# A change to a kernel

A Trainium2 kernel in raw Bass. Each change is traced through the code before it is run; then its result is given, and at the end why.

## The inputs

From the reference program:

~~~python
D_MODEL = 1024
BATCH = 1
SEQ = 256
DEPTH = 1
DEC_BATCH = 8
DEC_SEQ = 4
PAST_LEN = 2048
PAGE_SIZE = 128
ML_H = 4
ML_DK = 128
ML_DV = 128
ML_W = ML_H * ML_DV
MLSTM_CHUNK = 64
GD_H = 4
GD_DK = 128
GD_DV = 128
GD_W = GD_H * GD_DV
GD_CONV_CH = 2 * GD_H * GD_DK + GD_W
CONV_W = 4
GDN_CHUNK = 64
XA_H = 4
XA_DH = 128
XA_W = XA_H * XA_DH
MEM_LEN = 256
N_GROUPS = 4
EXPERTS_PER_GROUP = 4
N_EXPERTS = N_GROUPS * EXPERTS_PER_GROUP
TOP_K_IN_GROUP = 2
D_EXPERT = 512
EPS = 1e-6
IN_SIZES = (ML_H * ML_DK, ML_H * ML_DK, ML_W, ML_H, ML_H, ML_W,
            GD_CONV_CH, GD_H, GD_H, GD_W,
            XA_W,
            D_MODEL, D_MODEL, D_MODEL)
N_IN = sum(IN_SIZES)
kernel_name = 'hybrid_mlstm_gdn_memxattn_hmoe_step'
~~~

The reference program's inputs, by name, type and shape:

~~~text
x_prompt: float32 [1, 256, 1024]
x_sample: float32 [8, 4, 1024]
mem_prompt: float32 [1, 256, 1024]
cache_mem_k: float32 [1, 8, 256, 4, 128]
cache_mem_v: float32 [1, 8, 256, 4, 128]
state_mlstm_C: float32 [1, 8, 4, 128, 128]
state_mlstm_n: float32 [1, 8, 4, 128]
state_mlstm_m: float32 [1, 8, 4]
state_gdn_S: float32 [1, 8, 4, 128, 128]
state_gdn_conv: float32 [1, 8, 3, 1536]
norm_mix: float32 [1, 1024]
w_in: float32 [1, 1024, 7696]
b_igate: float32 [1, 4]
b_fgate: float32 [1, 4]
mlstm_norm: float32 [1, 512]
conv_w: float32 [1, 4, 1536]
a_log: float32 [1, 4]
dt_bias: float32 [1, 4]
gdn_norm: float32 [1, 128]
mem_norm: float32 [1, 1024]
w_mem_kv: float32 [1, 1024, 1024]
w_br_mlstm: float32 [1, 512, 1024]
w_br_gdn: float32 [1, 512, 1024]
w_br_xattn: float32 [1, 512, 1024]
w_out: float32 [1, 1024, 1024]
norm_ffn: float32 [1, 1024]
w_router_group: float32 [1, 1024, 4]
b_router_group: float32 [1, 4]
w_router_expert: float32 [1, 1024, 16]
b_router_expert: float32 [1, 16]
w_exp_gate: float32 [1, 16, 1024, 512]
w_exp_up: float32 [1, 16, 1024, 512]
w_exp_down: float32 [1, 16, 512, 1024]
final_norm: float32 [1024]
~~~

## The kernel

This version passes the check below. Parts that the changes do not touch are left out, as marked.

~~~python
from contextlib import ExitStack
import numpy as np
import concourse.bass as bass
from concourse import mybir
F32 = mybir.dt.float32
I32 = mybir.dt.int32
ALU = mybir.AluOpType
ACT = mybir.ActivationFunctionType
AX = mybir.AxisListType
D = 1024
KD = D // 128
SEQ, NB, DS = 256, 8, 4
NS = NB * DS
T = SEQ + NS
TILES = [(0, 128), (128, 128), (SEQ, NS)]
# ... lines 16 to 25 left out
G, EG = 4, 4
E = G * EG
SLOTS = 64
EPS = 1e-6
NEG = -1e30
RING, UNIT = 6, 4096
# ... lines 32 to 35 left out
PASSES = -(-T // SLOTS)
# ... lines 37 to 48 left out
C_BCOL = C_BROW + NB * NS
C_IOTA = C_BCOL + NB
C_TRI = C_IOTA + SLOTS
C_FIRST = C_TRI + 128
C_N = C_FIRST + 3 * EG
C_RST = C_N
C_Z = C_RST + T
C_ALL = C_Z + D
NONE = 4096.0
PASS_STEPS, POOL_TICKS = 13, 15
def constants():
# ... lines 60 to 72 left out
    t[:, C_IOTA:C_IOTA + SLOTS] = np.arange(SLOTS)
# ... lines 74 to 76 left out
    t[:, C_FIRST:C_FIRST + 3 * EG] = np.arange(3 * EG) % EG != 0
    return t
def bc(ap, *shape):
    return ap.to_broadcast(list(shape))
def build(nc, a, out):
# ... lines 82 to 86 left out
    ring = sb("ring", 128, RING, UNIT)
    cst = sb("cst", 128, C_N)
# ... lines 89 to 95 left out
    ident = cst[:, C_ID:C_ID + 128]
    at = [0]
    def tiny(*shape):
        n = int(np.prod(shape[1:]))
        v = small[0:shape[0], at[0]:at[0] + n]
        at[0] += n
        assert at[0] <= SMALL
        if len(shape) == 3:
            v = v.rearrange("p (a b) -> p a b", b=shape[2])
        if len(shape) == 4:
            v = v.rearrange("p (a b c) -> p a b c", b=shape[2], c=shape[3])
        return v
    def place(start, *shape):
        n = int(np.prod(shape[1:]))
        assert start + n <= ARENA, (start, shape)
        v = arena[0:shape[0], start:start + n]
        if len(shape) == 3:
            v = v.rearrange("p (a b) -> p a b", b=shape[2])
        if len(shape) == 4:
            v = v.rearrange("p (a b c) -> p a b c", b=shape[2], c=shape[3])
        return v, start + n
    NV = 3 * KD + H + 1 + NB * H
    vecT = tiny(128, NV)
    tailT = tiny(128, NCT, HIST * (NB + 1))
    V_MIX, V_MEM, V_ML, V_GD, V_FFN = 0, KD, 2 * KD, 2 * KD + H, 2 * KD + H + 1
    V_N0 = V_FFN + KD
    cwT = tiny(128, NCT, NB * HIST + CW)
    ss = tiny(128, 5)
    rstd = tiny(128, 5)
    gffn = tiny(128, KD)
    bias4 = tiny(H, 5)
    brb = tiny(128, 20)
    m0 = tiny(H, NB)
    dec = tiny(128, H, NCH)
    gl = tiny(128, H, NCH)
    cols = tiny(128, 3, 8, H)
    hs4 = tiny(128, 12, H)
    nst = tiny(128, NB * H + H)
    rst = tiny(128, 3)
    negmax = tiny(128, H)
    psumx = tiny(128, H)
# ... lines 137 to 144 left out
    def bank_of(name):
        return PS[:, uses[name][0], :]
# ... lines 147 to 150 left out
    def dstep(ins):
        steps["dve"] += 1
        ins.then_inc(dve_step, 1)
        nc.vector.wait_ge(dve_step, steps["dve"])
# ... lines 155 to 158 left out
    S = {}
    def sg(name):
        if name not in S:
            S[name] = sem(name)
        return S[name]
# ... lines 164 to 168 left out
    def spare(start, *shape):
        n = int(np.prod(shape[1:]))
        assert start + n <= (RING - RING0) * UNIT
# ... lines 172 to 180 left out
    xin, p = place(5828, 128, 5, D)
    memT, p = place(p, 128, KD, MEM)
    junk, p = place(p, 128, D)
# ... lines 184 to 219 left out
    Cs, _ = spare((RING - RING0) * UNIT - H * NB * DA, 128, H, NB, DA)
    qwm, _ = place(M0 + NB * DA, 128, H, NB, NS)
    tails, _ = place(M0, HIST * (NB + 1), CCH)
    mixed, p = place(B0, 128, 2, D)
# ... lines 224 to 251 left out
    dG, p = place(M0, 128, W)
    Ak = [dG, gtmp]
    AT, p = place(p, 128, W)
    Tm, p = place(p, 128, W)
    Um, p = place(p, 128, W)
    Xm, p = place(p, 128, W)
    vn, p = place(p, 128, W)
    Sp, p = place(p, 128, W)
    nwm, p = place(p, 128, H, NB, NS)
    qdm, q = place(B1, 128, H, NB, NS)
    Ss, vnb = [None] * 4, [None] * 2
    vnb[0] = brT[2][:, :, :].rearrange("p a b -> p (a b)")[0:NS, 0:NB * DH].rearrange("p (b v) -> p b v", b=NB)
    kds = cst[0:NS, C_SEL:C_SEL + W]
    vns = cst[0:NS, C_LVL + 256:C_LVL + 256 + W]
    Ss[0], q = spare(S0_, 128, NB, DH)
    Ss[1], q = spare(q, 128, NB, DH)
    Ss[2], q = spare(0, 128, NB, DH)
    Ss[3], q = spare(q, 128, NB, DH)
    vnb[1], q = spare(q, NS, NB, DH)
    x2, p = place(ARENA - 3 * D, 128, 3, D)
    sid = ctx.enter_context(nc.sbuf_tensor("sid", [128, 6], mybir.dt.uint32))
    xrows = nc.dram_tensor("moe_in", (E * SLOTS, D), F32, kind="Internal").ap()
    zrows = nc.dram_tensor("moe_out", (E * SLOTS, D), F32, kind="Internal").ap()
    hT_flat = hT[:, :, :].rearrange("p a b -> p (a b)")
    PAIR_STEP = B1
    h2p, p = place(B0, 128, 3, D)
    assert p <= PAIR_STEP
    x2T = hT[:, :, :]
    hg, p = place(M0, 128, KD, 4 * SLOTS)
    assert PAIR_STEP + UNIT <= M0 and p <= ARENA - 3 * D
    xg0, p = place(UNIT, 128, D)
    assert p <= B0
    xg = [xg0, hT_flat[:, 0:D]]
    gat = ring[:, 0:2, :].rearrange("p a b -> p (a b)")[:, 0:6 * D].rearrange("p (t k n) -> p t k n", t=3, k=2)
    gfin = cst[:, C_LVL + 512:C_LVL + 512 + D]
    assert C_LVL + 512 + D <= C_BCOL
    outp = [hT_flat[:, D:2 * D], brT[2][:, :, :].rearrange("p a b -> p (a b)")[:, 0:D]]
    actb = brT[0][:, :, :].rearrange("p a b -> p (a b)")[:, 512:1024].rearrange("p (a b) -> p a b", a=2)
    actT = [brT[0][:, :, :].rearrange("p a b -> p (a b)")[:, 256 * j:256 * j + 256] for j in range(2)]
    actT += [cst[:, C_LVL + 256 * j:C_LVL + 256 * j + 256] for j in range(2)]
    OUT_ORDER = ((0, 0), (0, 1), (2, 0), (2, 1), (1, 0), (1, 1))
    LAST_ORDER = (2, 0, 1)
    route = brT[1][:, :, :].rearrange("p a b -> p (a b)")
    sel = route[:, 0:6 * E].rearrange("p (t k e) -> p t k e", t=3, k=2)
# ... lines 296 to 301 stand in the diff
    oh2 = tiny(128, 3, 4)
# ... lines 303 to 309 stand in the diff
    scrap = tiny(1, NSCRAP)
    tick = tiny(1, 1)
    oh3 = tiny(128, 3, 4)
    le12 = tiny(128, 12)
    R0, R1, R2 = (brT[j][0:H] for j in range(3))
    ROW_I, ROW_F, ROW_A, ROW_B = (R0[:, j, :] for j in range(4))
    ROW_Z, ROW_E = R1[:, 0:2, :], R1[:, 2:4, :]
    ROW_RS, ROW_W, ROW_IW = (R1[:, j, :] for j in range(3))
    ROW_M, ROW_BC, ROW_G, ROW_KD = (R2[:, j, :] for j in range(4))
    ROW_RL = ROW_BC
    STK = [brT[1][:, 0, :], brT[2][:, 2, :]]
    (_, STK_W, STK_IW, STK_EN), (_, STK_B, STK_EG, STK_KD) = ([x[32 * q:32 * q + H] for q in range(4)] for x in STK)
    blk = brT[0][2 * 32:2 * 32 + H, 0, 0:2 * H * NCH].rearrange("p (j h c) -> p j h c", j=2, h=H)
    def forms(t):
        if t < 2:
            return qTt, kTt, qwTt, dT, sT
        return [sform[:, j, :] for j in range(5)]
    w_in = a["w_in"][0]
    def cols_of(w, c):
        return w[:, c:c + 512].rearrange("(c p) n -> p c n", p=128)
    units = []
    units.append(("kvK", cols_of(a["w_mem_kv"][0], 0)))
    units.append(("kvV", cols_of(a["w_mem_kv"][0], W)))
    for name, o in (("q", O_Q), ("k", O_K), ("v", O_V), ("mo", O_MO), ("g0", O_GQKV), ("g1", O_GQKV + W),
                    ("g2", O_GQKV + 2 * W), ("xq", O_XQ), ("gout", O_GOUT)):
        units.append((name, cols_of(w_in, o)))
    for kind, j, n in (("br", 0, 0), ("gate", 0, 0), ("gate", 0, 1), ("gate", 2, 0), ("br", 2, 0), ("gate", 2, 1),
                       ("gate", 1, 0), ("gate", 1, 1), ("br", 1, 0)):
        if kind == "br":
            w = a[("w_br_mlstm", "w_br_gdn", "w_br_xattn")[j]][0]
            units.append((("br", j), w.rearrange("(c p) n -> p c n", p=128)))
        else:
            units.append((("gate", j, n), cols_of(w_in, O_GATE + j * D + n * 512)))
    for n in range(2):
        units.append((("out", n), cols_of(a["w_out"][0], n * 512)))
    NU = len(units)
    unit_no = {name: n for n, (name, _) in enumerate(units)}
    unit_last = {}
    def unit_ready(name):
        n = unit_no[name]
        return ring_full[n % RING0], 16 * (n // RING0 + 1)
    def unit(name):
        return ring[:, unit_no[name] % RING0, :]
    GROUP = [("xT", j, (5, 6, 7, 5)[j]) for j in range(4)] + [("gu", e, e % 2) for e in range(4)]
# ... lines 354 to 369 left out
    def gunits(s_):
        if s_ < RING:
            return ring[:, s_:s_ + 2, :]
        return arena[:, 0:2 * PAIR_STEP].rearrange("p (a b) -> p a b", a=2)[:, :, 0:UNIT]
    def gunit(kind, e, g):
        s_ = gslot(kind, e, g)
        return ring[:, s_, :] if s_ < RING else arena[:, (s_ - RING) * PAIR_STEP:(s_ - RING) * PAIR_STEP + UNIT]
    def pair_rows(rows, pr_, g):
        r = SLOTS * (EG * g + 2 * pr_)
        return rows[r:r + 2 * SLOTS, :]
# ... lines 380 to 383 left out
        before = slot_before[s_] // RING0 + 1
# ... lines 385 to 391 left out
    def gtaken(kind, j, p, g):
        b, n = g_order(kind, j, p, g)
        return free[b], n
# ... lines 395 to 397 left out
    def gbank(kind, j):
        return PS[:, g_uses[(kind, j)][0], :]
    def gfull(kind, j):
        return full[g_uses[(kind, j)][0]]
# ... lines 402 to 409 left out
    def _(pe):
# ... lines 411 to 416 left out
        def turn_rows(j, banks):
            n = NS if j == 2 else 128
            for hf, b in enumerate(banks):
                o = use(("xT", j, hf), b)
# ... lines 421 to 452 left out
        pe.wait_ge(*taken(("xT", 4, 1)))
# ... lines 454 to 468 left out
        for hf in range(2):
# ... lines 470 to 481 left out
        pe.wait_ge(*taken(("xT", 2, 1)))
# ... lines 483 to 489 left out
        for u, name in enumerate(("q", "k", "v", "mo")):
# ... lines 491 to 493 left out
        for j, (name, b) in enumerate((("cols", 7), ("dec", 6))):
            o = use(name, b)
            for t, (t0, n) in enumerate(TILES):
# ... lines 497 to 503 left out
        def masked_rows(name, b, row, t):
            t0, n = TILES[t]
            neg = cst[0:n, C_NEGS:C_NEGS + n] if t == 2 else cst[0:n, C_NEGP:C_NEGP + n]
            o = use(name, b)
            pe.matmul(o[0:n, 0:H * n].rearrange("p (h l) -> p h l", h=H), ident[0:n, 0:n],
                      bc(neg.unsqueeze(1), n, H, n), start=True, stop=False)
            for h in range(H):
                ins = pe.matmul(o[0:n, h * n:(h + 1) * n], cst[0:H, C_SEL + 128 * h:C_SEL + 128 * h + n],
# ... lines 512 to 540 left out
        for t, (t0, n) in enumerate(TILES):
# ... lines 542 to 584 left out
            else:
# ... lines 586 to 595 left out
                for h in range(H):
                    pe.wait_ge(sg("vblk"), h + 1)
                    for g, (b0, b1) in enumerate(((0, 3), (3, 6), (6, 8))):
# ... lines 599 to 641 left out
        for t, (t0, n) in enumerate(TILES):
# ... lines 643 to 659 left out
        so = use("ss", 6)
# ... lines 661 to 707 left out
        def merge_part(j, nn, t, x):
# ... lines 709 to 714 left out
            wb_ = lambda k: unit(("br", j))[:, D * k + 512 * nn:D * k + 512 * nn + 512]
# ... lines 716 to 759 left out
        for t, (t0, n) in enumerate(TILES):
# ... lines 761 to 919 left out
                ins = pe.transpose(o[:, c * n:(c + 1) * n], x2[0:n, t, 512 * hf + 128 * c:512 * hf + 128 * c + 128],
                                   ident[0:n, 0:n])
            ins.then_inc(full[6 + hf], 1)
        def logits(t):
            t0, n = TILES[t]
            for k in range(KD):
                if k % 4 == 0:
                    pe.wait_ge(*taken(("x2T", t, k // 4)))
                ins = pe.matmul(lg[0:n, 20 * t:20 * t + 20], x2T[:, k, t0:t0 + n], wr[:, k, :],
                                start=(k == 0), stop=(k == KD - 1))
            return ins
        def keep_busy(n):
            pe.wait_ge(free[3], count[3])
            for _ in range(n):
                pe.matmul(PS[:, 3, :], ident, cst[:, 0:512], start=True, stop=True)
        turn_mixed(0, 1)
        project_out(0, 0)
        turn_mixed(1, 1)
        turn_mixed(2, 1)
        project_out(0, 1)
        project_out(2, 0)
        project_out(2, 1)
        turn_x2(0, 0)
        turn_x2(0, 1)
        project_out(1, 0)
        turn_x2(2, 0)
        turn_x2(2, 1)
        pe.wait_ge(sg("wr_in"), 32)
        lg = use("lg", 1)
        logits(0)
        project_out(1, 1)
        turn_x2(1, 0)
        logits(2)
        turn_x2(1, 1)
        logits(1).then_inc(full[1], 1)
        keep_busy(4)
        pe.wait_ge(sg("msk"), 1)
        pe.wait_ge(sg("ones"), 1)
        o = use("rank", 2)
        for t, (t0, n) in enumerate(TILES):
            for u in range(t + 1):
                ins = pe.matmul(o[0:n, E * t:E * t + E],
                                cst[0:n, C_TRI:C_TRI + n] if u == t else ones[:, 0:n],
                                msk[0:TILES[u][1], u, :], start=(u == 0), stop=(u == t))
# ... lines 964 to 974 stand in the diff
                for c in range(4):
                    ins = pe.transpose(o[:, 128 * c:128 * c + 128],
                                       xg[pr_][:, 512 * hf + 128 * c:512 * hf + 128 * c + 128], ident)
                ins.then_inc(gfull("xT", 2 * pr_ + hf), 1)
# ... lines 979 to 987 stand in the diff
                    turn_act(0, p, g)
                    turn_act(1, p, g)
                if e == 3 and g < G - 1:
                    turn_slots(1, p, g + 1)
            turn_act(2, p, g)
            down(0, p, g)
            turn_act(3, p, g)
            down(1, p, g)
        def gate_up(e, p, g):
            pe.wait_ge(*gready("g", e, p, g))
            pe.wait_ge(*gready("u", e, p, g))
            pe.wait_ge(*gtaken("gu", e, p, g))
            o = gbank("gu", e)
            w = gunits(gslot("g", e, g))
            for k in range(KD):
                if e % 2 == 0 and k % 4 == 0:
                    pe.wait_ge(*moved("xT", e + k // 4, p, g))
                for hf in range(2):
                    ins = pe.matmul(o[64 * hf:64 * hf + 64, :], hg[:, k, 64 * e:64 * e + 64],
                                    w[:, :, 512 * k + 256 * hf:512 * k + 256 * hf + 256],
                                    start=(k == 0), stop=(k == KD - 1))
            ins.then_inc(gfull("gu", e), 1)
        def turn_act(e, p, g):
            pe.wait_ge(sg("act"), (4 * p + g) * 4 + (e + 1))
            pe.wait_ge(*gtaken("aT", e, p, g))
            o = gbank("aT", e)
            for c in range(2):
                ins = pe.transpose(o[:, 128 * c:128 * c + 128], actb[:, e % 2, 128 * c:128 * c + 128], ident)
            ins.then_inc(gfull("aT", e), 1)
        def down(pr_, p, g):
            for e in (2 * pr_, 2 * pr_ + 1):
                pe.wait_ge(*moved("aT", e, p, g))
            for nn in range(2):
                if (g, pr_, nn) == (G - 1, 1, 0):
                    pe.wait_ge(sg("d_half"), 32 * (p + 1))
                else:
                    for x in range(2):
                        pe.wait_ge(*gready("d", 2 * pr_ + x, p, g))
                pe.wait_ge(*gtaken("dn", 2 * pr_ + nn, p, g))
                o = gbank("dn", 2 * pr_ + nn)
                for c in range(4):
                    hf, cc = c // 2, c % 2
                    for x in range(2):
                        w = gunit("d", 2 * pr_ + x, g)[:, D * c + 512 * nn:D * c + 512 * nn + 512]
# ... lines 1032 to 1034 left out
                ins.then_inc(gfull("dn", 2 * pr_ + nn), 1)
# ... lines 1036 to 1039 left out
        with pe.If(most > SLOTS):
# ... lines 1041 to 1044 left out
    def _(sp):
# ... lines 1046 to 1058 left out
        for k in range(0, KD, 2):
            sp.dma_start(unit("kvK")[:, 512 * k:512 * k + 1024].rearrange("p (c n) -> p c n", c=2),
                         units[0][1][:, k:k + 2, :]).then_inc(ring_full[0] if k == 6 else sg(f"kvK{k // 2}"), 16)
        for j, (t0, n) in enumerate(TILES):
            x = a["x_prompt"][0, t0:t0 + n, :] if j < 2 else a["x_sample"].rearrange("b s d -> (b s) d")
            sp.dma_start(xin[0:n, j, :], x).then_inc(sg(f"xin{j}"), 16)
        load_unit(1, *units[1])
        sp.dma_start(cst[:, C_NEGP:C_N], a["table"][:, C_NEGP:C_N]).then_inc(sg("cst_in"), 16)
        sp.dma_start(wg[:, :, 0:8], w_in[:, O_IF:O_IF + 8].rearrange("(c p) n -> p c n", p=128)) \
            .then_inc(sg("wg_in"), 16)
        sp.dma_start(wg[:, :, 8:16], w_in[:, O_GAB:O_GAB + 8].rearrange("(c p) n -> p c n", p=128)) \
            .then_inc(sg("wg_in"), 16)
        zrow = a["table"][:, C_Z:C_Z + D].unsqueeze(1)
        def last_reader(q, p):
            g, j = divmod(q, 6)
            kind, e = G_PAIRS[j]
            return gfilled("gu", e, p, g) if kind == "gu" else gfilled("dn", 2 * e + 1, p, g)
        def load_pair(q, p):
            first = isinstance(p, int)
            g, j = divmod(q, 6)
            kind, e = G_PAIRS[j]
            s_ = PAIR_SLOTS[q % NPAIR]
            if q >= NPAIR:
                sp.wait_ge(*last_reader(q - NPAIR, p))
            elif not first:
                sp.wait_ge(*last_reader(q - NPAIR + 6 * G, p - 1))
            elif s_ == 4:
                sp.wait_ge(sg("Ss_out"), 16 * H)
            elif s_ == 6:
                sp.wait_ge(*filled(("hbT", 2)))
                sp.wait_ge(sg("kv_out"), 32)
            else:
                for x in (s_, s_ + 1):
                    sp.wait_ge(*filled(unit_last[units[slot_before[x]][0]]))
            for kd_, ex in ((("g", e), ("u", e)) if kind == "gu" else (("d", 2 * e), ("d", 2 * e + 1))):
                w = a[{"g": "w_exp_gate", "u": "w_exp_up", "d": "w_exp_down"}[kd_]][0, EG * g + ex]
                if kd_ == "d":
                    src = w.rearrange("(c p) n -> p c n", p=128)
                else:
                    src = w.rearrange("(p c) n -> p c n", p=128)
                dst = gunit(kd_, ex, g).rearrange("p (c n) -> p c n", c=4 if kd_ == "d" else 8)
                if q == 6 * G - 1:
                    sp.dma_start(dst[:, :, 0:512], src[:, :, 0:512]).then_inc(sg("d_half"), 16)
                else:
# ... lines 1103 to 1109 stand in the diff
                    src = a["w_exp_down"][0, EG * g + ex].rearrange("(c p) n -> p c n", p=128)
                    dst = gunit("d", ex, g).rearrange("p (c n) -> p c n", c=4)
                    sp.dma_start(dst[:, :, 512:1024], src[:, :, 512:1024]) \
                        .then_inc(ring_full[gslot("d", ex, g)], 16)
        def load_pairs(p):
            for q in range(1 if isinstance(p, int) else 0, 6 * G):
                load_pair(q, p)
            for nn in range(2):
                sp.wait_ge(*moved("dn", 2 + nn, p, G - 1))
                sp.dma_start(pair_rows(zrows, 1, G - 1)[:, 512 * nn:512 * nn + 512],
                             outp[1][:, 512 * nn:512 * nn + 512]).then_inc(sg("z_last"), 16)
        for n, (name, src) in enumerate(units[2:], 2):
            if n == NU - 1:
                load_pair(0, 0)
            if n >= RING0:
                sp.wait_ge(*filled(unit_last[units[n - RING0][0]]))
            load_unit(n, name, src)
            if unit_no["gout"] <= n < unit_no["gout"] + 2:
                r = 512 * (n - unit_no["gout"])
                sp.dma_start(xrows[r:r + 512, :].rearrange("(p c) n -> p c n", p=128), bc(zrow, 128, 4, D)) \
                    .then_inc(sg("zeroed"), 16)
        load_pairs(0)
        sp.wait_ge(sg("flag"), 1)
        most = sp.value_load(flag[0:1, 0:1], min_val=0, max_val=T)
        with sp.If(most > SLOTS):
            with sp.Fori(1, PASSES) as p:
                sp.wait_ge(sg("added"), p)
                load_pairs(p)
        for i, t in enumerate(LAST_ORDER):
            t0, n = TILES[t]
            y = out["y_prompt"][0, t0:t0 + n, :] if t < 2 else out["y_sample"].rearrange("b s d -> (b s) d")
            sp.wait_ge(sg("y"), i + 1)
            sp.dma_start(y, x2[0:n, t, :]).then_inc(sg("y_out"), 16)
        sp.wait_ge(sg("y_out"), 48)
    @block.gpsimd
    def _(pool):
        small_in = sg("small_in")
        for dst, src in ((bias4[:, 0:1], a["b_igate"][0]), (bias4[:, 1:2], a["b_fgate"][0]),
                         (bias4[:, 2:3], a["dt_bias"][0]), (bias4[:, 3:4], a["a_log"][0])):
            pool.dma_start(dst, src.rearrange("(n a) -> n a", a=1)).then_inc(small_in, 16)
        pool.dma_start(brb[:, 0:G], a["b_router_group"][0].partition_broadcast(128)).then_inc(small_in, 16)
        pool.dma_start(brb[:, G:20], a["b_router_expert"][0].partition_broadcast(128)).then_inc(small_in, 16)
        pool.dma_start(rset, a["table"][0:H, C_RST:C_RST + T]).then_inc(small_in, 16)
        pool.dma_start(m0, a["state_mlstm_m"][0].rearrange("b h -> h b"), allow_slow_non_contiguous=True) \
# ... lines 1154 to 1206 left out
            pool.wait_ge(sg("V_read"), b - 3)
            pool.dma_start(Vb[b % 4], a["cache_mem_v"][0, b].rearrange("(c p) h d -> p c (h d)", p=128)) \
                .then_inc(sg(f"Vb{b % 4}"), 16)
        pool.wait_ge(*filled("hcs"))
        for h in range(H):
            if h == 2:
                pool.wait_ge(*filled(("raw", 2, 2)))
            pool.dma_start(Ss[h], a["state_gdn_S"][0, :, h].rearrange("b k v -> k b v")) \
                .then_inc(sg(f"Ss_in{h}"), 16)
        pool.wait_ge(sg("Spout"), 1)
        pool.dma_start(out["S_p"][0, 0].rearrange("h k v -> k h v"),
                       Sp.rearrange("p (h v) -> p h v", h=H)).then_inc(sg("Sp_out"), 16)
        pool.wait_ge(sg("Sp_out"), 16)
        pool.wait_ge(*filled(("hbT", 2)))
        for t, (t0, n) in enumerate(TILES):
            x = a["x_prompt"][0, t0:t0 + n, :] if t < 2 else a["x_sample"].rearrange("b s d -> (b s) d")
            pool.dma_start(x2[0:n, t, :], x).then_inc(sg("x2_in"), 16)
        for h in range(H):
            pool.wait_ge(sg("Ssd"), h + 1)
            pool.dma_start(out["S_s"][0, :, h].rearrange("b k v -> k b v"), Ss[h]).then_inc(sg("Ss_out"), 16)
        pool.dma_start(gfin, a["final_norm"].partition_broadcast(128)).then_inc(sg("gfin_in"), 16)
        ticks = [0]
        def waited(p):
            if not isinstance(p, int):
                pool.wait_ge(sg("tick"), POOL_TICKS * (p - 1) + (ticks[0] + 1))
                pool.tensor_tensor(tick, ident[0:1, 0:1], ident[0:1, 0:1], ALU.mult).then_inc(sg("tick"), 1)
                ticks[0] += 1
        def scatter_rows():
            for t, (t0, n) in enumerate(TILES):
                for k in range(2):
                    pool.indirect_dma_start(xrows, bass.IndirectOffsetOnAxis(sid[0:n, 2 * t + k:2 * t + k + 1], 0),
                                            h2p[0:n, t, :], None, bounds_check=E * SLOTS - 1, oob_is_err=False) \
                        .then_inc(sg("x_out"), 16)
        def gather_rows(signal):
            for t in LAST_ORDER:
                n = TILES[t][1]
                for k in range(2):
                    pool.indirect_dma_start(gat[0:n, t, k, :], None, zrows,
                                            bass.IndirectOffsetOnAxis(sid[0:n, 2 * t + k:2 * t + k + 1], 0),
                                            bounds_check=E * SLOTS - 1, oob_is_err=False) \
                        .then_inc(sg(f"{signal}{t}"), 16)
        def read_slots(pr_, p, g):
            waited(p)
# ... lines 1250 to 1255 stand in the diff
            for pr_ in range(2):
                if g + 2 < G:
                    pool.wait_ge(*gfilled("xT", 2 * pr_ + 1, p, g + 1))
                    read_slots(pr_, p, g + 2)
            for pr_ in range(2):
                if (g, pr_) == (G - 1, 1):
                    continue
                for nn in range(2):
                    pool.wait_ge(*moved("dn", 2 * pr_ + nn, p, g))
                waited(p)
                pool.dma_start(pair_rows(zrows, pr_, g), outp[pr_]).then_inc(sg(f"z_out{pr_}"), 16)
            if g == G - 1:
                for pr_ in range(2):
                    pool.wait_ge(sg(f"z_out{pr_}"), Z_SIGNALS[pr_] * (p + 1))
                pool.wait_ge(sg("z_last"), 32 * (p + 1))
                waited(p)
        pool.memset(tick, 0.0).then_inc(sg("tick"), 1)
        pool.wait_ge(sg("zeroed"), 32)
        pool.wait_ge(sg("h2p"), 3)
        pool.wait_ge(sg("sid"), 1)
        scatter_rows()
        for g in range(G):
            slots_group(0, g)
        pool.wait_ge(sg("flag"), 1)
        most = pool.value_load(flag[0:1, 0:1], min_val=0, max_val=T)
        with pool.If(most > SLOTS):
            with pool.Fori(1, PASSES) as p:
                gather_rows("gat")
                pool.wait_ge(sg("sid"), p + 1)
                waited(p)
                scatter_rows()
                for g in range(G):
                    slots_group(p, g)
                assert ticks[0] == POOL_TICKS
        gather_rows("last")
        for s, n in (("Ss_out", 16 * H), ("kv_out", 32), ("memk_out", 32), ("m_out", 32), ("n_out", 32), ("tail_out", 32),
                     ("gfin_in", 16), ("wr_in", 32)):
            pool.wait_ge(sg(s), n)
    @block.scalar
    def _(act):
        def run(o, i, f, **kw):
            return act.activation(o, i, f, **kw)
        act.preload_act_table_set("natural_log_exp_and_others")
        for i, j in enumerate((3, 4, 0, 1, 2)):
# ... lines 1300 to 1302 left out
            astep(run(rstd[0:n, j:j + 1], ss[0:n, j:j + 1], ACT.Ln, scale=1.0 / D, bias=EPS))
# ... lines 1304 to 1325 left out
        for hf in range(2):
# ... lines 1327 to 1333 left out
        run(ROW_E, ROW_E, ACT.Ln, bias=1.0).then_inc(sg("rowL"), 1)
        for t, (t0, n) in enumerate(TILES):
            rows_out("q", t, q_t, 1.0)
        for t, (t0, n) in enumerate(TILES):
            rows_out("k", t, k_t, QSCALE)
        act.wait_ge(sg("rowX"), 1)
        run(STK_EN, ROW_M, ACT.Exp, scale=-1.0)
# ... lines 1341 to 1345 left out
        for t, (t0, n) in enumerate(TILES):
# ... lines 1347 to 1356 left out
        for t, (t0, n) in enumerate(TILES):
# ... lines 1358 to 1407 left out
        for t, (t0, n) in enumerate(TILES):
# ... lines 1409 to 1414 left out
        for t, (t0, n) in enumerate(TILES):
# ... lines 1416 to 1468 left out
        for t, (t0, n) in enumerate(TILES):
# ... lines 1470 to 1519 left out
        for nn in range(2):
            for t, (t0, n) in enumerate(TILES):
# ... lines 1522 to 1525 left out
        def rms_x2(t, n, where):
            astep(run(where[0:n, :], x2[0:n, t, :], ACT.Square, accum_out=rst[0:n, t:t + 1]))
            astep(run(rst[0:n, t:t + 1], rst[0:n, t:t + 1], ACT.Ln, scale=1.0 / D, bias=EPS))
            run(rst[0:n, t:t + 1], rst[0:n, t:t + 1], ACT.Exp, scale=-0.5).then_inc(sg("rst"), 1)
        act.preload_act_table_set("natural_log_exp_and_others")
        for i, t in enumerate((0, 2, 1)):
# ... lines 1532 to 1534 left out
            rms_x2(t, n, xg[0])
            act.wait_ge(sg("rst"), i + 1)
            act.mul(h2p[0:n, t, :].rearrange("p (c f) -> p f c", c=KD), x2[0:n, t, :].rearrange("p (f c) -> p f c", c=KD),
                    rst[0:n, t:t + 1]).then_inc(sg("h2p"), 1)
# ... lines 1539 to 1543 left out
        def group(p, g):
            it = 4 * p + g
            def half_sigmoid(e):
                act.wait_ge(*gfilled("gu", e, p, g))
                act.wait_ge(sg("ea_free"), it * 4 + (e + 1))
                run(ea[:, e % 2, :], gbank("gu", e)[:, 0:256], ACT.Tanh, scale=0.5).then_inc(sg("ea"), 1)
            def act_out(e):
                act.wait_ge(*gfilled("aT", e, p, g))
                if g or not isinstance(p, int):
                    act.wait_ge(*gfilled("dn", 2 * (e // 2) + 1, p, g - 1))
                run(actT[e], gbank("aT", e)[:, 0:256], ACT.Copy).then_inc(gfree("aT", e), 1)
            def down_out(pr_):
                act.wait_ge(*gfilled("dn", 2 * pr_, p, g))
                if g or not isinstance(p, int):
                    act.wait_ge(*z_written(pr_, p, g))
                run(outp[pr_][:, 0:512], gbank("dn", 2 * pr_), ACT.Copy).then_inc(gfree("dn", 2 * pr_), 1)
# ... lines 1560 to 1572 left out
        with act.If(most > SLOTS):
# ... lines 1574 to 1577 left out
        for i, t in enumerate(LAST_ORDER):
            act.wait_ge(sg("x3"), i + 1)
            rms_x2(t, TILES[t][1], xg[0])
    @block.vector
    def _(dve):
        tt, ts, stt = dve.tensor_tensor, dve.tensor_scalar, dve.scalar_tensor_tensor
# ... lines 1584 to 1591 left out
        for j in (3, 4, 0, 1, 2):
            n = NS if j == 2 else 128
            if j == 0:
                for i, (_, m) in enumerate(TILES):
                    dve.wait_ge(sg("rstd"), i + 1)
                    ts(xin[0:m, i, :], xin[0:m, i, :], rstd[0:m, i:i + 1], None, ALU.mult).then_inc(sg("x_norm"), 1)
            for hf in range(2):
# ... lines 1599 to 1601 left out
                dve.wait_ge(*filled(("xT", j, hf)))
                tt(dst, bank_of(("xT", j, hf))[:, 0:4 * n].rearrange("p (c l) -> p c l", c=4),
                   bc(vecT[:, g0:g0 + 4].unsqueeze(2), 128, 4, n), ALU.mult).then_inc(freed(("xT", j, hf)), 1)
# ... lines 1605 to 1611 left out
        ts(ROW_Z[:, 0, :], gt[32:32 + H, 0:T], bias4[:, 1:2], None, ALU.add)
        dstep(ts(ROW_Z[:, 1, :], gt[64:64 + H, 0:T], bias4[:, 2:3], None, ALU.add))
        stt(ROW_E, ROW_Z, -1.0, ROW_Z, ALU.mult, ALU.min).then_inc(sg("rowZ"), 1)
        dstep(ts(ROW_I, gt[0:H, 0:T], bias4[:, 0:1], None, ALU.add))
        dve.wait_ge(sg("rowB"), 1)
        dstep(ts(ROW_B, ROW_B, 1.0, None, ALU.add))
# ... lines 1618 to 1621 left out
        dstep(ts(ROW_A, ROW_A, bias4[:, 4:5], -1.0, ALU.mult, ALU.mult))
# ... lines 1623 to 1637 left out
        for part, c, n in ((chunks_of, nch, L), (steps_of, NB, DS)):
            rl, rs, g, m = part(ROW_RL), part(ROW_RS), part(ROW_G), part(ROW_M)
            tt(part(ROW_W), rs, bc(rl[:, :, n - 1:n], H, c, n), ALU.add)
            tt(part(ROW_KD), bc(g[:, :, n - 1:n], H, c, n), g, ALU.subtract)
            if c == nch:
                tt(part(ROW_IW)[:, 1:, :], rl[:, 1:, :], bc(m[:, 0:c - 1, n - 1:n], H, c - 1, n), ALU.add)
                cp(part(ROW_IW)[:, 0, :], rl[:, 0, :])
            else:
                ins = tt(part(ROW_IW), rl, bc(m0.unsqueeze(2), H, c, n), ALU.add)
        ins.then_inc(sg("rowX"), 1)
        dve.wait_ge(sg("x_norm"), 3)
        for t, (t0, n) in enumerate(TILES):
# ... lines 1650 to 1659 left out
        idh = ident[64:64 + H, 64:64 + H].unsqueeze(2)
        for j, r in enumerate((STK_IW, STK_EG)):
            for c0, x in ((0, r[:, L - 1:SEQ:L]), (SEQ // L, r[:, SEQ + DS - 1:T:DS])):
                n = x.shape[1]
                ins = tt(blk[:, j, :, c0:c0 + n], bc(x.unsqueeze(1), H, H, n), bc(idh, H, H, n), ALU.mult)
        ins.then_inc(sg("blk"), 1)
        for t, (t0, n) in enumerate(TILES):
            dve.wait_ge(*taken(("mo", t)))
            dstep(ts(mo[0:n, t, :], mo[0:n, t, :], 0.5, 0.5, ALU.mult, ALU.add))
# ... lines 1669 to 1675 left out
        for t, (t0, n) in enumerate(TILES):
            for j, name in enumerate(("cols", "dec")):
# ... lines 1678 to 1682 left out
        for t, (t0, n) in enumerate(TILES):
            ins = ts(cols[0:n, t, COL_G, :], cols[0:n, t, COL_G, :], -1.0, None, ALU.mult)
# ... lines 1685 to 1690 left out
        def spread(c, t, n, width=DH):
            return bc(cols[0:n, t, c, :].unsqueeze(2), n, H, width)
# ... lines 1693 to 1708 left out
        for t, (t0, n) in enumerate(TILES):
# ... lines 1710 to 1743 left out
            else:
# ... lines 1745 to 1748 left out
                tt(qwm, bc(qwx.rearrange("p (h l) -> p h l", h=H).unsqueeze(2), 128, H, NB, n),
                   bc(cst[:, C_BROW:C_BROW + NB * n].rearrange("p (b l) -> p b l", b=NB).unsqueeze(1),
                      128, H, NB, n), ALU.mult).then_inc(sg("qwm"), 1)
                def masked_values(h):
                    if h >= 2:
                        dve.wait_ge(*filled(("Cs", h - 2, 2)))
                    tt(vblk[h % 2], bc(v_a[0:n, t, h * DA:(h + 1) * DA].unsqueeze(1), n, NB, DA),
                       bc(cst[0:n, C_BCOL:C_BCOL + NB].unsqueeze(2), n, NB, DA), ALU.mult) \
                        .then_inc(sg("vblk"), 1)
                masked_values(0)
                for h in range(H):
                    if h < H - 1:
                        masked_values(h + 1)
                    for g, (b0, b1) in enumerate(((0, 3), (3, 6), (6, 8))):
# ... lines 1763 to 1794 left out
            dstep(tt(heads(num[0:n, :]), heads(num[0:n, :]), bc(hs4[0:n, 5, :].unsqueeze(2), n, H, DH), ALU.mult))
            tt(num[0:n, :], num[0:n, :], mo[0:n, t, :], ALU.mult).then_inc(sg("ha"), 1)
            dve.wait_ge(*filled(("haT", t)))
            tt(brT[0][:, :, t0:t0 + n], bank_of(("haT", t))[:, 0:H * n].rearrange("p (h l) -> p h l", h=H),
               bc(vecT[:, V_ML:V_ML + H].unsqueeze(2), 128, H, n), ALU.mult).then_inc(freed(("haT", t)), 1)
# ... lines 1800 to 1820 left out
        def silu(g):
# ... lines 1822 to 1824 left out
            dstep(ts(e, e, 0.5, 0.5, ALU.mult, ALU.add))
# ... lines 1826 to 1828 left out
        tt(qm.rearrange("p h (b l) -> p h b l", b=NB), bc(xqT[:, :, SEQ:T].unsqueeze(2), 128, H, NB, NS),
           bc(cst[:, C_BROW:C_BROW + NB * NS].rearrange("p (b l) -> p b l", b=NB).unsqueeze(1),
# ... lines 1831 to 1839 left out
        for i in range(2):
# ... lines 1841 to 1848 left out
            tt(pr, pr, bc(psumx.unsqueeze(2), 128, H, MEM), ALU.mult).then_inc(sg("pr"), 1)
# ... lines 1850 to 1865 left out
        ts(pr[:, 0, :], pr[:, 0, :], psumx[:, 0:1], None, ALU.mult).then_inc(sg("pr"), 1)
        dve.wait_ge(*filled("spT"))
        for m in range(2):
            ins = tt(spT[:, m, :].rearrange("p (b h l) -> p b h l", b=NB, h=H),
                     bc(bank_of("spT")[:, 128 * m:128 * m + 128].rearrange("p (h l) -> p h l", h=H).unsqueeze(1),
                        128, NB, H, NS),
                     bc(cst[:, C_BROW:C_BROW + NB * NS].rearrange("p (b l) -> p b l", b=NB).unsqueeze(2),
# ... lines 1873 to 1904 left out
        def masked_values(h):
            if h >= 2:
                dve.wait_ge(*filled(("So2", h - 2, 1)))
            tt(vnb[h % 2], bc(vns[:, 128 * h:128 * h + 128].unsqueeze(1), NS, NB, DH),
               bc(cst[0:NS, C_BCOL:C_BCOL + NB].unsqueeze(2), NS, NB, DH), ALU.mult).then_inc(sg("vnb"), 1)
# ... lines 1910 to 1920 left out
        for t, (t0, n) in enumerate(TILES):
# ... lines 1922 to 1929 left out
            wide = lambda x: bc(x.unsqueeze(2), n, H, DH)
# ... lines 1931 to 1933 left out
            dstep(ts(s4(2), s4(2), QSCALE, None, ALU.mult))
# ... lines 1935 to 1963 left out
            idb = bc(ident[0:n, 0:n].unsqueeze(1), n, H, n)
            nl = 2 if t == 2 else LEVELS
            def between(lev):
                mk_ = cst[0:n, C_LVL + 128 * lev:C_LVL + 128 * lev + n]
                tt(blocks(Ak[lev % 2]), blocks(AT), bc(mk_.unsqueeze(1), n, H, n), ALU.mult) \
# ... lines 1969 to 2008 left out
            else:
                dve.wait_ge(*taken(("wT", t)))
                brow = bc(cst[:, C_BROW:C_BROW + NB * n].rearrange("p (b l) -> p b l", b=NB).unsqueeze(1),
                          128, H, NB, n)
                for dst, src in ((qdm, qdT), (nwm, kbT)):
                    ins = tt(dst, bc(src[:, 0:H * n].rearrange("p (h l) -> p h l", h=H).unsqueeze(2), 128, H, NB, n),
# ... lines 2015 to 2028 left out
            ts(brT[1][:, :, t0:t0 + n], bank_of(("hbT", t))[:, 0:H * n].rearrange("p (h l) -> p h l", h=H),
# ... lines 2030 to 2032 left out
        def mixed_out(t, hf):
            t0, n = TILES[t]
            dve.wait_ge(*filled(("mixT", t, hf)))
            ts(mixT[:, 4 * hf:4 * hf + 4, t0:t0 + n],
# ... lines 2037 to 2062 left out
        def x2T_out(t, hf):
            t0, n = TILES[t]
            dve.wait_ge(*filled(("x2T", t, hf)))
            tt(x2T[:, 4 * hf:4 * hf + 4, t0:t0 + n],
               bank_of(("x2T", t, hf))[:, 0:4 * n].rearrange("p (c l) -> p c l", c=4),
               bc(vecT[:, V_FFN + 4 * hf:V_FFN + 4 * hf + 4].unsqueeze(2), 128, 4, n), ALU.mult) \
# ... lines 2069 to 2082 left out
        for t, (t0, n) in enumerate(TILES):
# ... lines 2084 to 2086 left out
        dve.wait_ge(*taken("lg"))
        first = cst[:, C_FIRST:C_FIRST + 3 * EG]
        flat = lambda x: x.rearrange("p t e -> p (t e)")
        w4 = lambda x: bc(x.unsqueeze(2), 128, 3, 4)
        def best(o, x, m):
            dstep(dve.tensor_reduce(m, x, AX.X, ALU.max))
            dstep(tt(oh2, x, w4(m), ALU.is_equal))
            dstep(dve.tensor_tensor_scan(le12, first, flat(oh2), 0.0, ALU.mult, ALU.add))
            dstep(stt(flat(o), le12, 1.0, flat(oh2), ALU.is_equal, ALU.mult))
        best(oh, LG[:, :, 0:G], rt1[:, 0, :])
        tt(rtmp, LG[:, :, 0:G], w4(rt1[:, 0, :]), ALU.subtract).then_inc(sg("lge"), 1)
        le = LG[:, :, G:20].rearrange("p t (g e) -> p t g e", g=G)
        lesel = rkm[:, :, 0:4]
        by_group = lambda x: x.rearrange("p t (g e) -> p t g e", g=G)
        chosen = bc(oh.unsqueeze(3), 128, 3, G, EG)
        dstep(tt(by_group(le4), le, chosen, ALU.mult))
        dstep(dve.tensor_reduce(lesel, le4.rearrange("p t (g e) -> p t e g", g=G), AX.X, ALU.add))
        best(oh1, lesel, rt1[:, 1, :])
        dstep(stt(lesel, oh1, NEG, lesel, ALU.mult, ALU.add))
        best(oh3, lesel, rt1[:, 2, :])
        tt(rt1[:, 4, :], rt1[:, 2, :], rt1[:, 1, :], ALU.subtract).then_inc(sg("top"), 1)
        dstep(tt(oh2, oh1, oh3, ALU.add))
        tt(by_group(msk), bc(oh2.unsqueeze(2), 128, 3, G, EG), chosen, ALU.mult).then_inc(sg("msk"), 1)
        for k, o in enumerate((oh1, oh3)):
            ins = tt(sel[:, :, k, :].rearrange("p t (g e) -> p t g e", g=G), bc(o.unsqueeze(2), 128, 3, G, EG), chosen,
                     ALU.mult)
        dstep(ins)
        dstep(tt(prod, sel, bc(cst[:, C_IOTA:C_IOTA + E].unsqueeze(1).unsqueeze(1), 128, 3, 2, E), ALU.mult))
        dstep(dve.tensor_reduce(slot0, prod.rearrange("p t k e -> p (t k) e"), AX.X, ALU.add))
        dstep(ts(slot0, slot0, float(SLOTS), None, ALU.mult))
        dstep(dve.memset(rkm, 0.0))
        def slot_ids(p, step):
            step(ts(past, rank2, float(SLOTS), NONE, ALU.is_ge, ALU.mult))
            if not isinstance(p, int):
                step(ts(sidf, rank2, 0.0, NONE, ALU.is_lt, ALU.mult))
                step(tt(past, past, sidf, ALU.add))
            step(tt(sidf, rank2, slot0, ALU.add))
            tt(sid[:, :], sidf, past, ALU.add).then_inc(sg("sid"), 1)
        def pass_weights(step):
            for k in range(2):
                ins = ts(w_in_pass.rearrange("p (t k) -> p k t", k=2)[:, k, :],
                         past.rearrange("p (t k) -> p k t", k=2)[:, k, :], 0.0, None, ALU.is_equal)
            step(ins)
            for k in range(2):
# ... lines 2131 to 2137 stand in the diff
        dstep(tt(prod, bc(rkm.unsqueeze(2), 128, 3, 2, E), sel, ALU.mult))
        dstep(dve.tensor_reduce(rank2, prod.rearrange("p t k e -> p (t k) e"), AX.X, ALU.add))
        slot_ids(0, dstep)
        dstep(dve.tensor_reduce(rt1[0:1, 11, 0:1], bank_of("rank")[0:1, 3 * E:4 * E], AX.X, ALU.max))
        cp(flag[0:1, 0:1], rt1[0:1, 11, 0:1]).then_inc(sg("flag"), 1)
        mark(freed("rank"), 1)
        dve.wait_ge(sg("lge_r"), 1)
        dstep(dve.tensor_reduce(rt1[:, 3, :], rtmp, AX.X, ALU.add))
        dstep(dve.reciprocal(rt1[:, 3, :], rt1[:, 3, :]))
        dve.wait_ge(sg("top_r"), 1)
        dstep(ts(rt1[:, 6, :], rt1[:, 5, :], 1.0, None, ALU.add))
        dstep(dve.reciprocal(rt1[:, 6, :], rt1[:, 6, :]))
        dstep(tt(rt1[:, 6, :], rt1[:, 6, :], rt1[:, 3, :], ALU.mult))
        dstep(tt(rt1[:, 7, :], rt1[:, 6, :], rt1[:, 5, :], ALU.mult))
        pass_weights(dstep)
        mark(sg("ea_free"), 2)
        def add_rows(t, signal, p, step):
            n = TILES[t][1]
            dve.wait_ge(sg(f"{signal}{t}"), 32 * p)
            xx = x2[0:n, t, :]
            step(stt(xx, gat[0:n, t, 0, :], w_in_pass[0:n, 2 * t:2 * t + 1], xx, ALU.mult, ALU.add))
            ins = stt(xx, gat[0:n, t, 1, :], w_in_pass[0:n, 2 * t + 1:2 * t + 2], xx, ALU.mult, ALU.add)
            if signal == "last":
                ins.then_inc(sg("x3"), 1)
            else:
                step(ins)
        def slots_out(pr_, p, g):
            for hf in range(2):
                j = 2 * pr_ + hf
                dve.wait_ge(*gfilled("xT", j, p, g))
                tt(hg[:, 4 * hf:4 * hf + 4, 128 * pr_:128 * pr_ + 128], gbank("xT", j).rearrange("p (c l) -> p c l", c=4),
                   bc(gffn[:, 4 * hf:4 * hf + 4].unsqueeze(2), 128, 4, 128), ALU.mult).then_inc(gfree("xT", j), 1)
        def group(p, g):
            it = 4 * p + g
            if g == 0:
                slots_out(0, p, 0)
                slots_out(1, p, 0)
            for e in range(EG):
                ee, ab = ea[:, e % 2, :], actb[:, e % 2, :]
                dve.wait_ge(sg("ea"), it * 4 + (e + 1))
                stt(ee, ee, 1.0, gbank("gu", e)[:, 0:256], ALU.add, ALU.mult).then_inc(sg("silu"), 1)
                dve.wait_ge(sg("silu"), it * 4 + (e + 1))
                if e >= 2:
                    dve.wait_ge(*gfilled("aT", e - 2, p, g))
                stt(ab, ee, 0.5, gbank("gu", e)[:, 256:512], ALU.mult, ALU.mult).then_inc(sg("act"), 1)
# ... lines 2183 to 2187 left out
            for pr_ in range(2):
                dve.wait_ge(*gfilled("dn", 2 * pr_ + 1, p, g))
                if g or not isinstance(p, int):
                    dve.wait_ge(*z_written(pr_, p, g))
                cp(outp[pr_][:, 512:1024], gbank("dn", 2 * pr_ + 1)).then_inc(gfree("dn", 2 * pr_ + 1), 1)
# ... lines 2193 to 2196 left out
        with dve.If(most > SLOTS):
            with dve.Fori(1, PASSES) as p:
# ... lines 2199 to 2206 left out
                pass_step(ts(rank2, rank2, -float(SLOTS), None, ALU.add))
# ... lines 2208 to 2225 left out
_OUTS = [("y_prompt", (1, SEQ, D)), ("y_sample", (NB, DS, D)),
# ... lines 2227 to 2247 left out
~~~

## The check

Each version is built for the chip and then run in the instruction-level simulator with its race detector on. The run must end, and the outputs must be finite and agree with the reference within bounds. A version can fail by a data race, a semaphore race, a deadlock, NaN or inf, wrong values, a read of memory that it has not written, or a refusal by the build. The simulator fills memory that was never written with NaN and refuses most reads of bytes that still belong to an earlier tile.

## Change 1, to the kernel above

~~~diff
--- before.py
+++ after.py
@@ -296,6 +296,9 @@
     prod = route[:, 6 * E:12 * E].rearrange("p (t k e) -> p t k e", t=3, k=2)
     slot0, rank2, past, sidf, w_in_pass = (route[:, 12 * E + 8 * j:12 * E + 8 * j + 6] for j in range(5))
     ea = route[:, 256:768].rearrange("p (a b) -> p a b", a=2)
+    FIRST_PAIRS = 2
+    pick = [route[:, 768:768 + 6 * SLOTS].rearrange("p (t n) -> p t n", t=3),
+            place(UNIT + D, 128, 3, 2 * SLOTS)[0]][0:FIRST_PAIRS]
     LG = tiny(128, 3, 20)
     oh = tiny(128, 3, 4)
     oh1 = tiny(128, 3, 4)
@@ -303,7 +306,8 @@
     rtmp = tiny(128, 3, 4)
     rt1 = tiny(128, 12, 3)
     msk = tiny(128, 3, E)
-    cmb = tiny(128, 3, E)
+    not_in = tiny(128, 3, EG)[:, :, 0:2 * FIRST_PAIRS]
+    first_rank = tiny(128, 3, EG)[:, :, 0:2 * FIRST_PAIRS]
     rkm = tiny(128, 3, E)
     le4 = tiny(128, 3, E)
     wr = tiny(128, KD, 20)
@@ -964,11 +968,27 @@
         for u, (t0, n) in enumerate(TILES):
             ins = pe.matmul(o[0:1, 3 * E:4 * E], ones[0:n, 0:1], msk[0:n, u, :], start=(u == 0), stop=(u == 2))
         ins.then_inc(full[2], 1)
-        keep_busy(12)
+        keep_busy(3)
         for b in range(8):
             g_base[b] = count[b]
+        def pick_rows(pr_):
+            pe.wait_ge(sg("h2p"), 3)
+            pe.wait_ge(sg("pick"), pr_ + 1)
+            for hf in range(2):
+                pe.wait_ge(*gtaken("xT", 2 * pr_ + hf, 0, 0))
+                o = gbank("xT", 2 * pr_ + hf)
+                for c in range(4):
+                    for t, (t0, n) in enumerate(TILES):
+                        ins = pe.matmul(o[:, 128 * c:128 * c + 128],
+                                        h2p[0:n, t, 512 * hf + 128 * c:512 * hf + 128 * c + 128],
+                                        pick[pr_][0:n, t, :], start=(t == 0), stop=(t == 2))
+                ins.then_inc(gfull("xT", 2 * pr_ + hf), 1)
         def turn_slots(pr_, p, g):
-            pe.wait_ge(*((sg(f"xg{pr_}"), 16 * (3 * p + g)) if g else (sg(f"xf{pr_}"), 16 * (p + 1))))
+            if g == 0 and isinstance(p, int) and pr_ < FIRST_PAIRS:
+                pick_rows(pr_)
+                return
+            pe.wait_ge(*((sg(f"xg{pr_}"), 16 * (3 * p + g)) if g else
+                         (sg(f"xf{pr_}"), 16 * (p + (pr_ >= FIRST_PAIRS)))))
             for hf in range(2):
                 pe.wait_ge(*gtaken("xT", 2 * pr_ + hf, p, g))
                 o = gbank("xT", 2 * pr_ + hf)
@@ -979,9 +999,10 @@
         def group(p, g):
             if g == 0:
                 turn_slots(0, p, 0)
-                turn_slots(1, p, 0)
             for e in range(EG):
                 gate_up(e, p, g)
+                if e == 0 and g == 0:
+                    turn_slots(1, p, 0)
                 if e == 1 and g < G - 1:
                     turn_slots(0, p, g + 1)
                 if e == 2:
@@ -1103,7 +1124,7 @@
                     sp.dma_start(dst, src).then_inc(ring_full[gslot(kd_, ex, g)], 16)
             if q == NPAIR - 1:
                 sp.wait_ge(sg("x_out"), 96 * (p + 1))
-                for pr_ in range(2):
+                for pr_ in range(FIRST_PAIRS if first else 0, 2):
                     sp.dma_start(xg[pr_], pair_rows(xrows, pr_, 0)).then_inc(sg(f"xf{pr_}"), 16)
             if q == 6 * G - 1:
                 for ex in (2, 3):
@@ -1250,6 +1271,7 @@
             pool.dma_start(xg[pr_], pair_rows(xrows, pr_, g)).then_inc(sg(f"xg{pr_}"), 16)
         def slots_group(p, g):
             if g == 0:
+                pool.wait_ge(sg("x_out"), 96 * (p + 1))
                 for pr_ in range(2):
                     pool.wait_ge(*gfilled("xT", 2 * pr_ + 1, p, 0))
                     read_slots(pr_, p, 1)
@@ -2131,7 +2153,17 @@
                 ins = tt(w_in_pass.rearrange("p (t k) -> p k t", k=2)[:, k, :],
                          w_in_pass.rearrange("p (t k) -> p k t", k=2)[:, k, :], rt1[:, 6 + k, :], ALU.mult)
             step(ins)
+        dstep(dve.memset(first_rank, 0.0))
+        dstep(ts(not_in, msk[:, :, 0:2 * FIRST_PAIRS], 0.0, NONE, ALU.is_equal, ALU.mult))
         dve.wait_ge(*filled("rank"))
+        for t, (t0, n) in enumerate(TILES):
+            ins = tt(first_rank[0:n, t, :], bank_of("rank")[0:n, E * t:E * t + 2 * FIRST_PAIRS], not_in[0:n, t, :], ALU.add)
+        dstep(ins)
+        for pr_ in range(FIRST_PAIRS):
+            tt(pick[pr_].rearrange("p t (e j) -> p t e j", e=2),
+               bc(cst[:, C_IOTA:C_IOTA + SLOTS].unsqueeze(1).unsqueeze(1), 128, 3, 2, SLOTS),
+               bc(first_rank[:, :, 2 * pr_:2 * pr_ + 2].unsqueeze(3), 128, 3, 2, SLOTS), ALU.is_equal) \
+                .then_inc(sg("pick"), 1)
         for t, (t0, n) in enumerate(TILES):
             ins = cp(rkm[0:n, t, :], bank_of("rank")[0:n, E * t:E * t + E])
         dstep(ins)
~~~

### Trace

1. Hunks in order.
- 296: `pick[0]` is `route[:, 768:1152]`; `pick[1]` is arena words 5120 to 5504.
- 303: `cmb` (48 words) gives way to `not_in` and `first_rank` (12 words each).
- 964: `keep_busy(3)`; new `pick_rows` on PE with semaphores `h2p` and `pick`, writing the `xT` banks 5, 6, 7, 5; the `xf` threshold changes.
- 979: `turn_slots(1, p, 0)` moves behind `gate_up(0)`.
- 1103: SP skips the `xf` loads in the first pass.
- 1250: pool waits on `x_out` before its slot reads.
- 2131: DVE builds `not_in`, `first_rank` and both `pick` tiles.

2. Sizes. T = 256 + 32 = 288, so one `brT` tile flattens to 4*288 = 1152 words, as the passing slices `brT[j][:, 0..3, :]` show. `pick[0]` needs 3*128 = 384 words and ends at exactly 1152. In `route`, `sel` and `prod` end at 192, the five small vectors end at 12*16+8*4+6 = 230, and `ea` ends at 768. No overlap. The small pool shrinks by 24 words. No printed line reads `cmb`.

3. Does `pick[1]` touch a live arena buffer? `xg0` is 4096 to 5120 and ends where it begins. Arena weight slot 6 is 0 to 4096; slot 7 starts at `PAIR_STEP = B1`. `h2p` starts at `B0` and fills 3072 words up to at most `B1`. The printed assertion gives only `B0 >= 5120`, while `pick[1]` needs `B0 >= 5504`. The definition of `B0` is left out, as are the early tenants of 5120 to 5504. The printed lines show no overlap, but this is a residual risk.

4. Which rows are selected? `msk[:, :, 0:4]` covers experts 0 to 3, the whole of group 0. Pair 0 takes `first_rank[:, :, 0:2]`, pair 1 takes 2:4; `pair_rows` for g = 0 uses rows 0 to 127 and 128 to 255, the same experts. For a chosen token `not_in` is 0 and `first_rank` is its rank; `slot_ids` uses the same rank with `rank2 + slot0` and discards ranks of 64 or more. The iota row holds 0 to 63, so rank 5 gives a one in column 5, rank 70 gives none, and an unchosen token has 4096 plus a rank and gives none. Empty slots give zero columns, matching the zeroed `xrows`.

5. Rows of the short tile. `first_rank` is zeroed over 128 partitions; t = 2 fills only 0:32. Partitions 32 to 127 of `pick[.][:, 2, :]` therefore have a false one in column 0. Does PE read them? It reads `pick[pr_][0:n, t, :]` with n = 32 and `h2p[0:n, t, ...]`. This closes, and no unwritten byte is read, since the memset precedes the full-width compare. `msk` is written over 128 partitions by `by_group(msk)`.

6. Is the matmul result laid out like the transpose? Stationary `[n, 128]` features, moving `[n, 128]` slots: output is features by slots, `[128, 128]` at column 128*c. A transpose of `xg[pr_]` gave the same form, and the scatter also used `h2p` as its source, so the permuted feature order agrees. Contraction runs over tokens 128, 128 and 32.

7. Four accumulation groups share a bank. For c = 0 the three matmuls have start true, false, false and complete before c = 1 starts. The start of c = 1 clears the written bits of the whole bank but not its data, as the Trainium skill's PSUM page says. No later matmul adds to the c = 0 columns, so the cleared bits do no harm. 512 fp32 columns fill one bank.

8. DVE legality and ordering. `first_rank` takes one PSUM input and one SBUF input. The compare has three free dims, 3 x 2 x 64, with all starts at partition 0; iota steps 0, 0, 1 and rank steps 4, 1, 0. `dstep` follows the memset, the `not_in` op and the last `first_rank` op, so every read follows a wait. `msk` itself has no `dstep`, but the following `dstep(ins)` waits for a later operation; the Trainium skill's TensorE page describes DVE as strict FIFO. The rank bank is read after `dve.wait_ge(*filled("rank"))`, and released later by `mark(freed("rank"), 1)`. C_IOTA is above `C_BCOL`; `gfin` ends below `C_BCOL` and `actT` below it, so iota survives.

9. PE reads. `h2p` is read after `wait_ge(sg("h2p"), 3)`, its three ACT increments. `pick[0]` needs `pick` at 1 and `pick[1]` needs 2; increments come from the compares themselves in order. Nothing rewrites either tile in the printed lines. The last readers of `brT[1]` before that were PE merges, issued before logits and rank, and the DVE writes of `pick` follow rank.

10. Can the moved `turn_slots(1)` deadlock? PE: picks 0, then `gate_up(0)` waits for `moved` xT 0 and 1, which DVE supplies in `slots_out(0)`. DVE then waits for xT 2 in `slots_out(1)`. PE reaches that after `gate_up(0)`, whose bank 0 is free from earlier use. xT 3 in bank 5 waits for xT 0, already moved. DVE does not need ACT's `ea` before this. `gate_up(2)` needs xT 2 and 3, both filled by then. Within banks 5, 6, 7 the order of uses is unchanged; `gu` uses banks 0 and 1. The body of `g_order` is left out, but per-bank order stays.

11. `xf` counts. First pass: `range(2, 2)` issues none and `turn_slots` returns early, so PE waits on none. Pass p = 1: SP adds 16, and PE waits 16*(1+0) = 16. Pass 2: 32 against 32. `xg` counts stay 16*(3p+g): 16 at p = 0, g = 1 and 64 at p = 1, g = 1.

12. Removed ordering. Formerly pool's group 1 reads followed the scatter through SP and `xf`. The new `pool.wait_ge(sg("x_out"), 96 * (p + 1))` replaces it: six DMAs of 16 give 96 per pass. Can SP's wait at 96 be met by pass 1 increments? Pool needs `z_last` at 32 before pass 1, and SP issues those after its own wait. Closed.

13. First writes of `xg`. `xg[0]` held ACT's junk square; pool waited for `h2p` 3 and for filled xT 1 before loading. `xg[1]` lies on `x2T`; filled xT 3 comes after all logits matmuls on PE, which complete in program order. `hg` is written after xT fills, which follow `h2p` 3, which follows the x2 loads, issued after `Sp_out`. That chain does not need the removed load.

14. Remaining counters: `waited` calls per pass are unchanged, so `POOL_TICKS` 15 holds; the new DVE steps lie outside the pass loop, so `PASS_STEPS` holds. `keep_busy` affects only bank 3.

15. Weighing. No fault follows from the printed lines. The riskiest new access is DVE's write of `pick[1]` at 5120 to 5504, above `xg0`, closed on its lower side by `place(UNIT, 128, D)` ending at 5120 and open on its upper side only through the unseen `B0` and old tenants. The riskiest replaced order, the slot reads after the scatter, closes with pool's `x_out` wait. The forecast is a pass.

Verdict before the run: it passes the check (chance of passing: 82 in 100).

### Result

The version passed the check.

## Why change 1 passed

A near version failed with a data race:

~~~text
RaceCondition: Single-core race (core 0)
READ(moe_in) without proper synchronization with prior op WRITE(moe_in) that updates x_out to 16, but this READ only waited on x_out >= 0. Both are SDMA packets (numbered per (queue, engine) ring, over the whole run, in the order their producers registered them): prior is packet #61 on SWDGE queue 0 (qPoolDynamic) engine 3; current is packets on SWDGE queue 0 (qPoolDynamic) engines 0,1,2,3,4,5,6,7,8,9,10,11,12,13,14,15 (#67 on engine 0): one is a single packet on engine 3 and the other is sprayed over several engines, of which that one is not known to move, alone, the bytes both touch, so no r [cut]
[cut]
~~~

From that version to this one:

~~~diff
--- before.py
+++ after.py
@@ -1272,4 +1272,5 @@
         def slots_group(p, g):
             if g == 0:
+                pool.wait_ge(sg("x_out"), 96 * (p + 1))
                 for pr_ in range(2):
                     pool.wait_ge(*gfilled("xT", 2 * pr_ + 1, p, 0))
~~~

The risky place is the DRAM buffer `xrows` ("moe_in"). Pool writes it with six indirect DMAs in `scatter_rows()` and reads it with `pool.dma_start(xg[pr_], pair_rows(xrows, pr_, g))`.

Before the change, the reads for g = 1 came behind `gfilled("xT", ...)`. PE filled those banks only after `xf`, and SP signalled `xf` only after waiting for `x_out` at 96 * (p + 1). In the first pass `range(FIRST_PAIRS if first else 0, 2)` is now empty and `pick_rows` reads `h2p` in SBUF, so a filled `xT` bank says nothing about the scatter. The added `pool.wait_ge(sg("x_out"), 96 * (p + 1))` restores the order: 3 tiles x 2 choices x 16 = 96.

The near version differs by that line alone. Its message names a READ of moe_in against a WRITE that takes `x_out` to 16, with the reader having waited on `x_out >= 0`. The pair is likely the first scatter DMA and an early g = 1 slot read; the message prints no source lines. Both are on SWDGE queue 0. The deciding rule is in the Trainium skill's DMA page, and the message agrees: a shared queue does not order a DMA that reads what an earlier DMA wrote; a wait for the earlier DMA's full completion count does.

The trace in hindsight. Step 12 decided it: it saw that the path through SP and `xf` was gone in the first pass and closed the gap with the new wait, counting 96 correctly. 

Step 3 left the upper side of `pick[1]` (5120 to 5504) open because `B0` and the earlier tenants are not printed. The clean run settles that for the simulator. Step 10 rested on the left-out body of `g_order`, and the pass settles that the moved `turn_slots(1, p, 0)` does not hang in the first pass. Whether the checked inputs enter `most > SLOTS` is not shown, so the later-pass counts in steps 11 and 12 rest on the code.

To carry over. When a consumer is switched from a DRAM round trip to an on-chip source, list every other reader of that DRAM buffer that was ordered only through the consumer's old wait, and check that each now waits for the writers' full DMA count, even on the same queue.
